# A change to a kernel

A Trainium2 kernel in raw Bass. Each change is traced through the code before it is run; then its result is given, and at the end why.

## The inputs

From the reference program:

~~~python
D_MODEL = 1024
BATCH = 1
SEQ = 256
DEPTH = 2
HEAD_DIM = 64
SCALE = HEAD_DIM ** -0.5
ROPE_THETA = 10000.0
NORM_EPS = 1e-5
BAND = 128
A_HEADS = 8
A_KV_HEADS = 2
A_GROUP = A_HEADS // A_KV_HEADS
CMP_BLOCK = 32
CMP_STRIDE = 16
CMP_HIDDEN = 256
SEL_BLOCK = 64
SEL_TOPK = 16
NSA_WINDOW = 512
NSA_QBLOCK = 64
N_BRANCH = 3
B_HEADS = 8
B_KV_HEADS = 2
B_GROUP = B_HEADS // B_KV_HEADS
B_WINDOW = 128
C_HEADS = 16
C_PATTERNS = ((128, 1), (512, 4), (2048, 16))
A_Q = A_HEADS * HEAD_DIM
A_KV = A_KV_HEADS * HEAD_DIM
A_GATES = A_HEADS * N_BRANCH
B_Q = B_HEADS * HEAD_DIM
B_KV = B_KV_HEADS * HEAD_DIM
EVEN_IN = A_Q + 6 * A_KV + A_GATES + B_Q + 2 * B_KV
EVEN_MIX = A_Q + B_Q
ODD_IN = 3 * C_HEADS * HEAD_DIM
ODD_MIX = C_HEADS * HEAD_DIM
FFN_HIDDEN = -(-8 * D_MODEL // (3 * 256)) * 256
N_EVEN = (DEPTH + 1) // 2
N_ODD = DEPTH // 2
D_HEAD = 64
GRID_W = 64
Q_BLOCK = 128
RMS_EPS = 1e-6
H_A = D_MODEL // (2 * D_HEAD)
WIN_R = 8
WIN_C = 16
H_B = D_MODEL // (2 * D_HEAD)
def setup_inputs(seed=0):
    out = dict(first_inputs(seed))
    for name, value in second_inputs(seed + 1).items():
        if name != "x":
            out[name + "_2"] = value
    return out
def setup_inputs(seed=0):
    import zlib
    import numpy as np
    out = dict(_drawn_inputs(seed))
    spreads = {}
    factors = {'attn_norm': 4.511,
     'final_norm': 2.747,
     'cmp_pe_k': 8.0,
     'cmp_pe_v': 7.512,
     'sinks': 6.771,
     'gq_a_2': 6.423,
     'gk_a_2': 6.609,
     'rpb_a_2': 3.394,
     'gq_b_2': 8.0,
     'gk_b_2': 8.0,
     'g_cq_2': 8.0,
     'g_ckv_2': 5.942,
     'gq_c_2': 8.0,
     'gk_c_2': 8.0,
     'gq_d_2': 13.576,
     'lam_q1_2': 36.768,
     'lam_k1_2': 64.0,
     'lam_q2_2': 2.699,
     'lam_k2_2': 37.957,
     'gk_d_2': 4.001,
     'g_sub_d_2': 8.0}
    for name, (base, spread) in spreads.items():
        noise = np.random.default_rng([zlib.crc32(name.encode()), seed]).standard_normal(out[name].shape)
        drawn = base * np.exp(spread * noise) if base else spread * noise
        out[name] = __import__('jax').numpy.asarray(drawn.astype(out[name].dtype))
    for name, factor in factors.items():
        out[name] = (out[name] * factor).astype(out[name].dtype)
    return out
~~~

## The kernel

This version passes the check below. Parts that the changes do not touch are left out, as marked.

~~~python
import numpy as np
import concourse.bass as bass
from concourse import mybir
from contextlib import ExitStack
F32 = mybir.dt.float32
F32R = mybir.dt.float32r
BF16 = mybir.dt.bfloat16
ALU = mybir.AluOpType
ACT = mybir.ActivationFunctionType
AX = mybir.AxisListType
P = 128
T = 256
NT = T // P
D = 1024
KT = D // P
# ... lines 16 to 75 left out
FIRST, LAST = {}, {}
# ... lines 77 to 84 left out
DENSE, _d = {}, 0
# ... lines 86 to 88 left out
    DENSE[_name] = _d
    _d += _n
OUTS = ("w_out_e", "w_out_o", "w_out_e_2", "w_out_o_2")
BANK = {d: 2 * (d % 2) for d in range(_d)}
# ... lines 93 to 148 left out
    elif _kind in ("HT", "KV", "CS", "CT"):
# ... lines 150 to 171 left out
DVE_1 = [("lo", 2, 0), ("lo", 2, 1), ("take", 0), ("lo", 2, 2), ("ROT", 0), ("take", 1), ("ROT", 1), ("lo", 2, 3),
# ... lines 173 to 180 left out
         ("ML", 5), ("lo", 6, 3), ("lo", 7, 0), ("ML", 6), ("ML", 7), ("lo", 7, 1), ("lo", 7, 2), ("lo", 7, 3)]
# ... lines 182 to 195 left out
ACT_2 = [("hi", 2, 0), ("hi", 2, 1), ("take", 0), ("SQ", "qa"), ("RR",), ("hi", 2, 2), ("hi", 2, 3), ("hi", 3, 0),
         ("take", 1), ("hi", 3, 1), ("SQ", "ka"), ("hi", 3, 2), ("hi", 3, 3), ("hi", 4, 0), ("hi", 4, 1), ("D", 0),
         ("take", 2), ("hi", 5, 0), ("hi", 5, 1), ("D", 2), ("E", 0, 0), ("E", 0, 1), ("take", 3), ("hi", 5, 2),
# ... lines 199 to 205 stand in the diff
         ("MH", 6), ("hi", 8, 0), ("MH", 7), ("hi", 8, 1), ("hi", 8, 2), ("hi", 8, 3)]
DVE_2 = [("RD",), ("GT",), ("lo", 2, 0), ("take", 0), ("lo", 2, 1), ("RED", "qa"), ("lo", 2, 2), ("lo", 2, 3), ("take", 1),
         ("SCL", "qa"), ("lo", 3, 0), ("lo", 3, 1), ("lo", 3, 2), ("RED", "ka"), ("take", 2), ("SCL", "ka"),
         ("lo", 3, 3), ("lo", 4, 0), ("lo", 4, 1), ("lo", 5, 0), ("X", 0, 0), ("X", 0, 1), ("lo", 5, 1), ("take", 3),
         ("D", 1), ("X", 1, 0), ("X", 1, 1), ("RED", "qb"), ("SC", 0, 0), ("D", 3), ("SC", 0, 1), ("take", 4),
# ... lines 211 to 220 stand in the diff
for _name, _n in [("norm3", 4), ("hidden1", 1), ("norm5", 4)]:
    number(_name, range(_n))
for _kind, *_at in PE_2:
    if _kind == "prep":
        number("prep2", _at)
    elif _kind == "T":
        number("attn2", (2 * _at[0] + _at[1],))
# ... lines 228 to 236 left out
        ("out", 0, 3)]
ACT_3 = [("take", 0), ("hi", 2, 0), ("LAMX",), ("hi", 2, 1), ("hi", 2, 2), ("hi", 2, 3), ("hi", 3, 0), ("hi", 3, 1),
         ("take", 1), ("SQ", "qd"), ("hi", 4, 0), ("LH", 0), ("hi", 5, 0), ("hi", 5, 1), ("hi", 5, 2), ("take", 2),
# ... lines 240 to 249 stand in the diff
         ("take", 1), ("LAMS",), ("lo", 3, 0), ("lo", 3, 1), ("RED", "qd"), ("LL", 0), ("lo", 4, 0), ("lo", 5, 0),
         ("SCL", "qd"), ("lo", 5, 1), ("take", 2), ("ROT", "qd"), ("RED", "kd"), ("lo", 5, 2), ("LL", 1),
         ("take", 3), ("D", 1), ("SCL", "kd"), ("take", 4), ("ROT", "kd"), ("KCAT",), ("lo", 5, 3), ("lo", 6, 0),
# ... lines 253 to 266 stand in the diff
        number("lora", _at)
    elif _kind == "prep":
        number("prep3", _at)
    elif _kind == "T":
        number("attn3", (2 * _at[0] + _at[1],))
NORM_HI = {"norm0": 0, "norm1": 4, "norm2": 8, "norm3": 12, "norm5": 16, "norm6": 20}
STAGES = ("attn0", "attn1", "attn2", "attn3")
INST0 = {"attn0": 0, "attn1": 24, "attn2": 40, "attn3": 56}
PAIR0 = {"attn0": 0, "attn1": 8, "attn2": 16, "attn3": 24}
# ... lines 276 to 289 left out
def net(nc, a, out):
    ctx = ExitStack()
    sems = {}
    def sem(name):
        if name not in sems:
            sems[name] = ctx.enter_context(nc.semaphore(name))
        return sems[name]
# ... lines 297 to 319 left out
    gb = place("gb", [P, D])
# ... lines 321 to 328 left out
    hA = place("hA", [P, NT, D])
# ... lines 330 to 345 left out
    ps = ctx.enter_context(nc.psum_tensor("ps", [P, 8, 512], F32))
    TB, OB, SUM = 4, 6, 3
# ... lines 348 to 361 left out
    gT = z[:, 4608:6656].rearrange("p (k t) -> p k t", k=KT)
    heads = lambda ap, w=HD: ap.rearrange("p t (h d) -> p t h d", d=w)
    kd = extra[:, 0:2560].rearrange("p (t h c d) -> p t h c d", t=NT, h=10, c=2)
# ... lines 365 to 385 left out
    odp = z[:, 0:1024].rearrange("p (f n) -> p f n", f=2)
# ... lines 387 to 395 left out
    gates = small[:, 200:248].rearrange("p (t h b) -> p t h b", t=NT, h=8)
    esink = small[:, 280:296].rearrange("p (h t) -> p h t", t=NT)
    lam = small[:, 296:300]
    cm, cden, cfac = small[:, 300:316], small[:, 316:332], small[:, 332:348]
# ... lines 400 to 405 stand in the diff
    kcT = small[:, 664:694]
    H1, KC, VC = OB + 1, 0, 64
    NORM_ORDER = {0: 0, 1: 1, 2: 2, 3: 3, 5: 4, 6: 5}
    NORM_EVENTS = {"ss": 4, "ms": 2, "rstd": 2, "h": 4}
    def norm_sem(what, k):
        return sem(f"norm4_{what}" if k == 4 else f"norm_{what}")
    def norm_at(what, k):
# ... lines 413 to 419 stand in the diff
    t_drained = [sem("t_drained_even"), sem("t_drained_odd")]
    t_hi = sem("t_hi")
    scores_ready, max_ready, exp_ready = sem("scores_ready"), sem("max_ready"), sem("exp_ready")
    probs_ready, pv_done = sem("probs_ready"), sem("pv_done")
    mix_prod, mix_hi, mix_lo = sem("mix_prod"), sem("mix_hi"), sem("mix_lo")
# ... lines 425 to 437 left out
        src = a[name][0][rows].rearrange("(k p) n -> p k n", p=P)
# ... lines 439 to 465 left out
        w, buf, lo = {"qp": (P, z0, 0), "qr": (P, hA, 0), "bq": (P, z0, 1304), "q": (P, z1, 0), "k": (P, z1, 1024),
                      "qa": (P, z2, 0), "ka": (P, z2, 512), "qb": (P, z2, 1536), "qd": (P, z3, 416),
                      "kd": (P, z3, 928), "qc": (MLA_D, lo_q, 0), "kc": (MLA_D, hA, 0)}[kind]
        return buf[:, t, lo + i * w:lo + (i + 1) * w]
    def pair_row(stage, kind, h):
        lo = HD * (h % 2)
        return reg[lo:lo + HD, BLOCK[stage][kind, h // 2], :]
    def dup_row(stage, kind, h, like):
        lo = HD * (like % 2)
# ... lines 475 to 536 left out
    def mix_tile(stage, p):
        k = p - PAIR0[stage]
        return k if stage != "attn3" else (k + 4) % 8
# ... lines 540 to 557 left out
    CHUNK_3 = {1: ("w_in_o_2", 1), 2: ("w_in_o_2", 2), 3: ("w_cq_b_2", 0), 4: ("w_ckv_b_2", 0), 5: ("w_in_o_2", 3),
# ... lines 559 to 579 left out
    def product_of(stage, p):
        k = p - PAIR0[stage]
        if stage == "attn2" and k < 4:
            return osum[:, k, :]
        lo = 1024 if stage == "attn2" else 0
        return tmp[:, lo + (p % 2) * T:lo + (p % 2) * T + T]
# ... lines 586 to 599 left out
    def _(sp):
# ... lines 601 to 603 left out
        for n in range(len(UNITS)):
# ... lines 605 to 608 left out
            if n >= RING:
                sp.wait_ge(units_used, n - RING + 1)
            for dst, src in unit_parts(n):
                sp.dma_start(dst, src).then_inc(slot_full[n % RING], 16)
        for c in range(2):
            for t in range(NT):
                sp.wait_ge(acc_free[t], DENSE["w_out_o_2"] + c + 1)
# ... lines 616 to 619 left out
    def _(pool):
# ... lines 621 to 645 left out
        g.memset(hA[:, :, 512:1024], 0.0).then_inc(sem("zeros"), 1)
        for t in range(NT):
            pool.wait_ge(acc_free[t], DENSE["w_in_e"] + 2)
# ... lines 649 to 667 left out
        def window(h):
# ... lines 669 to 676 left out
            pool.sem_inc(sem("bias_ready"), 1)
# ... lines 678 to 688 left out
        for what, at in POOL_2:
            if what == "POW":
# ... lines 691 to 693 left out
        for what, *at in POOL_3:
            if what == "POW" and at[0] == "lora":
                power("lora", lora_rs, lora_ss, 4)
            elif what == "POW":
                lo = AT_3[at[0]]
                power(at[0], hrs[:, lo:lo + 16], hss[:, lo:lo + 16], 16)
# ... lines 700 to 710 stand in the diff
        split_to = [0]
        def split(upto):
            for u in range(split_to[0], min(upto, len(UNITS))):
# ... lines 714 to 716 left out
                if u >= RING:
                    act.wait_ge(units_used, u - RING + 1)
                size = UNITS[u][3] * UNITS[u][4]
                n.activation(w_hi[:, u % RING, 0:size], w_raw[:, u % RING, 0:size], ACT.Copy).then_inc(hi_ready, 1)
            split_to[0] = max(split_to[0], min(upto, len(UNITS)))
        def load_gain(k, wait, dst=None):
# ... lines 723 to 726 left out
            act.dma_start(gb[:, :] if dst is None else dst, src.partition_broadcast(P))\
# ... lines 728 to 733 left out
        def high(k, t):
            for q in range(2):
                f = FILL[f"norm{k}", 2 * t + q]
                act.wait_ge(t_filled, f + 1)
                n.activation(norm_dst(hT_hi, 2 * t + q), ps[:, TB + f % 2, :].rearrange("p (b t) -> p b t", b=4),
                             ACT.Copy).then_inc(t_hi, 1)
# ... lines 740 to 750 left out
        def drain(stage, fills):
            for k in fills:
                f = FILL[stage, k]
                if f % 2 == 0:
                    act.wait_ge(t_filled, f + 1)
                    rows = MLA_D if stage == "prep3" and k >= 4 else P
                    n.activation(reg[0:rows, 2 * k:2 * k + 2, :].rearrange("p b t -> p (b t)"),
                                 ps[0:rows, TB, :], ACT.Copy).then_inc(t_drained[0], 1)
        def take(name, c, dst, dense=None, done=None):
            d = DENSE[name] + c if dense is None else dense
            act.wait_ge(units_used, done)
# ... lines 762 to 766 left out
            n.activation(dst[0][:, 0, lo:lo + w], ps[:, BANK[d], 0:w], ACT.Copy, scale=factor).then_inc(acc_free[0], 1)
# ... lines 768 to 771 left out
        def ffn(layer):
            split(LAST[f"gu{layer}", 0] + AHEAD)
            for t in range(NT):
                g = layer * FT + t
                if t:
                    act.wait_ge(units_used, LAST[f"gu{layer}", 0])
                else:
                    act.wait_ge(even_up, layer + 1)
                n.activation(silu_g[:, t, :], ps[:, t, 0:T], ACT.Silu).then_inc(silu_ready, 1)
# ... lines 781 to 785 left out
            for c in range(1, FT // 2):
# ... lines 787 to 789 left out
                n.activation(silu_g[:, :, :], gu_sum[:, :, 0, :], ACT.Silu).then_inc(silu_ready, 1)
                split(ahead + 2)
                act.wait_ge(hid32_ready, layer * (PAIRS + 2) + 2 + c)
                n.activation(hid_hi[:, 2 * c:2 * c + 2, :], hid32[:, :, :], ACT.Copy).then_inc(hid_hi_ready, 1)
# ... lines 794 to 796 left out
        def mix_high(stage, e):
# ... lines 798 to 801 left out
            elif stage == "attn3" and p - PAIR0[stage] < 4:
# ... lines 803 to 805 left out
                n.activation(od_sq_pair[:, k, :], ps[:, OB + p % 2, 0:T], ACT.Square).then_inc(mix_hi, 1)
                return
            else:
                act.wait_ge(mix_prod, prods(stage, p))
                src = product_of(stage, p)
            n.activation(mix_halves(stage)[0][:, mix_tile(stage, p), :], src, ACT.Copy).then_inc(mix_hi, 1)
        def high_raw(k, fill):
            f = FILL[f"norm{k}", fill]
            act.wait_ge(t_drained[f % 2], f // 2 + 1)
            n.activation(norm_dst(hT_hi, fill), raw_block(k, fill), ACT.Copy).then_inc(t_hi, 1)
# ... lines 816 to 848 left out
        def transposed(stage, j):
# ... lines 850 to 854 left out
            n.activation(probT[:, i % 4, 0:w], ps[:, TB + f % 2, 0:w], ACT.Copy).then_inc(t_drained[f % 2], 1)
# ... lines 856 to 866 left out
        def compressed_values():
# ... lines 868 to 871 left out
            n.activation(kcT, ps[:, b, KC:KC + 2 * CMP], ACT.Copy, scale=SCALE).then_inc(sem("kc_sb"), 1)
# ... lines 873 to 876 left out
        def heads_0():
            for what, *at in ACT_0:
# ... lines 879 to 884 left out
                elif what == "GEXP":
                    for t in range(NT):
                        act.wait_ge(acc_free[t], DENSE["w_in_e"] + 3)
                    n.activation(small[:, 200:248].rearrange("p (t n) -> p t n", t=2), z0[:, :, 1280:1304], ACT.Exp,
                                 scale=-1.0).then_inc(sem("gate_exp"), 1)
# ... lines 890 to 893 left out
                elif what == "H1":
                    act.wait_ge(units_used, LAST["cmp_v_w1", 0])
                    n.activation(h1, ps[:, H1, 0:256], ACT.Copy).then_inc(sem("h1"), 1)
                elif what == "HX":
                    act.wait_ge(t_filled, FILL["HT", 0] + 1)
                    n.activation(sig, ps[:, TB + FILL["HT", 0] % 2, 0:128], ACT.Exp, scale=-1.0).then_inc(sem("h1_exp"), 1)
# ... lines 900 to 909 left out
                elif what == "MH":
                    if at[0] == 0:
                        act.wait_ge(units_used, LAST["w_in_e", 4])
# ... lines 913 to 950 left out
        def square_final(t, c):
            act.wait_ge(acc_free[t], DENSE["down1"] + c + 1)
# ... lines 953 to 988 left out
        def squares_2(name):
            c, lo, hi, read = squared[name]
            for t in range(NT):
                act.wait_ge(acc_free[t], DENSE["w_in_e_2"] + c + 1)
# ... lines 993 to 1002 left out
        def sum_out(k):
            p = PAIR0["attn2"] + k
            act.wait_ge(pv_done, INST0["attn2"] + 2 * k + 2)
            act.wait_ge(t_filled, max(FILL["prep2", j] for j in range(4)) + 1)
            n.activation(osum[:, k, :], ps[:, OB + p % 2, 0:T], ACT.Copy).then_inc(sem("sums_out"), 1)
        def heads_2():
            for what, *at in ACT_2:
# ... lines 1010 to 1017 left out
                elif what == "E":
                    exponents("attn2", 2 * at[0] + at[1])
                elif what == "C":
                    transposed("attn2", 2 * at[0] + at[1])
                elif what == "OS":
# ... lines 1023 to 1034 stand in the diff
        projection_out("w_out_e_2")
        norm_out("w_out_e_2", 6)
        split(LAST["w_in_o_2", 0] + AHEAD)
        def take_3(c):
            act.wait_ge(units_used, LAST[CHUNK_3[c]] if c else LAST["w_in_o_2", 0])
            for d, buf, lo, w in dest_3(c):
                n.activation(buf[:, 0, lo:lo + w], ps[:, BANK[d], 0:w], ACT.Copy).then_inc(acc_free[0], 1)
        def squares_3(name):
            if name == "kc":
# ... lines 1044 to 1046 left out
            else:
                d = DENSE_3[{"qd": 1, "kd": 2, "qc": 3}[name]][-1]
                for t in range(NT):
                    act.wait_ge(acc_free[t], d + 1)
            n.activation(squares_of(name), heads_of(name), ACT.Square).then_inc(sem(name + "_sq"), 1)
        def drain_3(k):
# ... lines 1053 to 1055 left out
            n.activation(reg[0:rows, 2 * k:2 * k + 2, :].rearrange("p b t -> p (b t)"), ps[0:rows, TB + f % 2, :],
                         ACT.Copy).then_inc(t_drained[f % 2], 1)
        def heads_3():
            for what, *at in ACT_3:
# ... lines 1060 to 1066 left out
                elif what == "LH":
                    f = FILL["lora", at[0]]
                    act.wait_ge(t_filled, f + 1)
                    n.activation(lr_hi[:, 2 * at[0]:2 * at[0] + 2, :].rearrange("p b t -> p (b t)"),
                                 ps[:, TB + f % 2, :], ACT.Copy).then_inc(sem("lora_hi"), 1)
# ... lines 1072 to 1075 left out
                elif what == "E":
                    exponents("attn3", 2 * at[0] + at[1])
                elif what == "C":
                    transposed("attn3", 2 * at[0] + at[1])
                elif what == "OD":
                    if at[0] == 0:
# ... lines 1082 to 1097 stand in the diff
                    n.activation(hT_hi[:, 4 + 2 * hf:6 + 2 * hf, :].rearrange("p h t -> p (h t)"), odp[:, hf, :],
                                 ACT.Copy).then_inc(sem("od_hi"), 1)
                elif what == "MH":
                    mix_high("attn3", 2 * at[0] + 1)
# ... lines 1102 to 1104 left out
    def _(dve):
# ... lines 1106 to 1129 left out
        def scale(k, t, q, dst=None, g=None):
# ... lines 1131 to 1173 left out
        def wait_taken(name, count):
            for t in range(NT):
                dve.wait_ge(acc_free[t], DENSE[name] + count)
        def take(d, buf, lo, w, done):
            dve.wait_ge(units_used, done)
            k = {DENSE[name] + c: k for name, k in RAW_NORM.items() for c in range(5)}.get(d)
            if k is not None:
                dve.wait_ge(norm_sem("rstd", k), norm_at("rstd", k) + 2)
                v.tensor_scalar(buf[:, 1, lo:lo + w], ps[:, BANK[d] + 1, 0:w], rstd[:, 1:2], None, ALU.mult)\
                 .then_inc(acc_free[1], 1)
                return
            v.tensor_copy(buf[:, 1, lo:lo + w], ps[:, BANK[d] + 1, 0:w]).then_inc(acc_free[1], 1)
# ... lines 1186 to 1190 left out
        def add(name, t, c):
# ... lines 1192 to 1195 left out
            v.tensor_tensor(x[:, t, cols], x[:, t, cols], ps[:, BANK[d] + t, :], ALU.add)\
             .then_inc(acc_free[t], 1)
        def added(name, t):
            dve.wait_ge(acc_free[t], DENSE[name] + 2)
        def add_down(layer, t):
# ... lines 1201 to 1203 left out
            else:
                dve.wait_ge(units_used, LAST[name, FT - 1])
# ... lines 1206 to 1220 left out
        def ffn(layer):
# ... lines 1222 to 1231 left out
            for c in range(1, FT // 2):
                ahead = LAST[f"gu{layer}", c] + AHEAD
                dve.wait_ge(units_used, LAST[f"gu{layer}", c])
# ... lines 1235 to 1279 left out
        def heads_1():
            for what, *at in DVE_1:
# ... lines 1282 to 1285 left out
                elif what == "ROT":
# ... lines 1287 to 1291 left out
                elif what == "SC":
                    scaled("attn1", *at)
                elif what == "ML":
                    mix_low("attn1", 2 * at[0] + 1)
        def rope_1(c):
            wait_taken("w_qkv_o", c + 1)
            lo = COLS["w_qkv_o"][0][c][0]
            sec = heads(z1[:, :, lo:lo + 512])
            rotate(sec, [sec], rope_q if lo < 1024 else rope, 8, 32)
            dve.sem_inc(sem("qk1_ready"), 1)
# ... lines 1302 to 1308 stand in the diff
            else:
# ... lines 1310 to 1316 stand in the diff
                return
            src = product_of(stage, p) if gated(stage, e) else ps[:, OB + p % 2, 0:T]
            dve.wait_ge(mix_hi, p + 1)
            k = mix_tile(stage, p)
# ... lines 1321 to 1338 left out
        dve.sem_inc(sem("q0_ready"), 1)
# ... lines 1340 to 1379 left out
        def keys_0(chunks, at, row, ready):
            wait_taken("w_in_e", chunks)
            rotate(heads(z0[:, :, at:at + P]), [kd[:, :, row:row + 2, 0, :], kd[:, :, row:row + 2, 1, :]], rope, 2, 32)
            dve.sem_inc(sem(ready), 1)
        def queries_0(k):
# ... lines 1385 to 1387 left out
            dve.sem_inc(sem("bq_ready"), 1)
        def maximum_0(p, h):
# ... lines 1390 to 1394 left out
            elif h:
# ... lines 1396 to 1398 left out
                dve.sem_inc(max_ready, 2)
                v.tensor_tensor(esink[:, k:k + 2, :], negm[:, i:i + 2, :],
                                bc(sinks[:, k:k + 2].unsqueeze(2), [P, 2, 2]), ALU.add).then_inc(sem("sink_shift"), 1)
# ... lines 1402 to 1494 left out
        def projection_out(name, index, k, eps):
            split(LAST[name, 1] + AHEAD)
            dve.wait_ge(units_used, LAST[name, 0])
# ... lines 1498 to 1506 left out
            dve.wait_ge(units_used, LAST[name, 1])
# ... lines 1508 to 1524 left out
        def tokens_gained(t):
            if t == 0:
                dve.wait_ge(sem("gain4_in"), 16)
            for c in range(2):
                cols = slice(c * 512, c * 512 + 512)
                v.tensor_tensor(hA[:, t, cols], x[:, t, cols], gb[:, cols], ALU.mult).then_inc(sem("x_gained"), 1)
        def stats_both(t):
# ... lines 1532 to 1534 left out
            dve.sem_inc(norm_sem("ms", 4), 1)
# ... lines 1536 to 1554 left out
        def head_stats(name, at, H, w, src):
            dve.sem_inc(sem(name + "_in"), 1)
# ... lines 1557 to 1563 left out
        def head_scale(name, at, H, w, src, g=None):
# ... lines 1565 to 1603 left out
        def scale_2(name):
            if name == "qa":
                head_scale("qa", 0, 8, HD, qa, gain("gq_a_2"))
                dve.sem_inc(sem("qa_ready"), 1)
            elif name == "ka":
                head_scale("ka", 16, 8, HD, ka, gain("gk_a_2"))
                dve.sem_inc(sem("ka_ready"), 1)
# ... lines 1611 to 1614 left out
        def rotate_2(name, k):
            if name == "qb":
                half = qb[:, :, 4 * k:4 * k + 4, :]
                rotate_axial(half, [half], 0, 1, 4)
                dve.sem_inc(sem("qb_ready"), 1)
            else:
                rotate_axial(kb, [kb_dup[:, :, :, 0, :], kb_dup[:, :, :, 1, :]], 2, 3, 2)
                dve.sem_inc(sem("kb_ready"), 1)
        def heads_2():
            for what, *at in DVE_2:
# ... lines 1625 to 1639 left out
                elif what == "ROT":
                    rotate_2(*at)
                elif what == "D":
                    drain_2(at[0])
                elif what == "X":
# ... lines 1645 to 1650 stand in the diff
                    for b in range(2):
                        g = 4 * (at[0] - 5) + 2 * b
                        sums = ps[:, BANK[DENSE["gate_e"]] + b, :].rearrange("p (k t) -> p k t", k=2)
                        v.tensor_tensor(gT[:, g:g + 2, :], sums, bc(rstd_row.unsqueeze(1), [P, 2, T]), ALU.mult)\
                         .then_inc(acc_free[b], 1)
# ... lines 1656 to 1660 left out
                elif what == "MP":
                    mix_product("attn2", 2 * at[0] + 1)
                elif what == "ML":
                    mix_low("attn2", 2 * at[0] + 1)
# ... lines 1665 to 1667 left out
        def lora_stats():
            for t in range(NT):
                dve.wait_ge(acc_free[t], DENSE["w_in_o_2"] + 1)
            for t in range(NT):
                for k, (lo, w) in enumerate(((0, 256), (256, 128))):
                    link(v.tensor_tensor_reduce(out=tmp[:, 0:w], in0=z3[:, t, lo:lo + w], in1=z3[:, t, lo:lo + w],
                                                scale=1.0 / w, scalar=0.0, op0=ALU.mult, op1=ALU.add,
# ... lines 1675 to 1684 left out
        def lambda_dots():
            for k in range(2):
                link(v.tensor_tensor_reduce(out=tmp[:, 0:HD], in0=gain(f"lam_q{k + 1}_2"), in1=gain(f"lam_k{k + 1}_2"),
                                            scale=1.0, scalar=0.0, op0=ALU.mult, op1=ALU.add,
                                            accum_out=ldot[:, k:k + 1]))
            dve.sem_inc(sem("lam_dots"), 1)
# ... lines 1691 to 1701 left out
        def keys_c():
            for t in range(NT):
                dve.wait_ge(acc_free[t], DENSE["w_ckv_b_2"] + 2)
            v.tensor_copy(kcat[:, :, :, 0:64], lo_kv.rearrange("p t (h d) -> p t h d", d=128)[:, :, :, 0:64])
            link(v.tensor_copy(kcat[:, :, :, 64:96], bc(z3[:, :, 384:416].unsqueeze(2), [P, NT, 8, 32])))
            dve.sem_inc(sem("kcat"), 1)
# ... lines 1708 to 1718 left out
        def rotate_3(name):
# ... lines 1720 to 1722 left out
            dve.sem_inc(sem(name + "_ready"), 1)
# ... lines 1724 to 1729 left out
        def heads_3():
            for what, *at in DVE_3:
# ... lines 1732 to 1757 left out
                elif what == "ROT":
# ... lines 1759 to 1761 left out
                elif what == "D":
                    drain_3(at[0])
                elif what == "X":
# ... lines 1765 to 1775 stand in the diff
                     .then_inc(sem("od_ms"), 1)
                elif what == "DG":
                    dve.wait_ge(sem("od_rstd"), 1)
                    for hf in range(2):
                        v.tensor_tensor(od_sq[:, hf, :].rearrange("p (k c) -> p k c", c=P),
                                        bc(ident.unsqueeze(1), [P, 4, P]),
                                        bc(od_rstd[:, 4 * hf:4 * hf + 4].unsqueeze(2), [P, 4, P]), ALU.mult)\
                         .then_inc(sem("od_diag"), 1)
                elif what == "ON":
                    hf = at[0]
                    dve.wait_ge(sem("od_gated"), 1)
                    dve.wait_ge(sem("od_factor"), hf + 1)
                    v.scalar_tensor_tensor(out=odp[:, hf, :], in0=odp[:, hf, :], scalar=gsub[:, 0:1],
                                           in1=ps[:, OF[hf], :], op0=ALU.mult, op1=ALU.mult)\
                     .then_inc(sem("od_normed"), 1)
                elif what == "OL":
                    hf = at[0]
                    dve.wait_ge(sem("od_hi"), hf + 1)
                    hi_, lo_ = (b[:, 4 + 2 * hf:6 + 2 * hf, :].rearrange("p h t -> p (h t)") for b in (hT_hi, hT_lo))
                    v.tensor_tensor(lo_, odp[:, hf, :], hi_.bitcast(F32), ALU.subtract).then_inc(sem("od_done"), 1)
                elif what == "MP":
                    mix_product("attn3", 2 * at[0] + 1)
                elif what == "ML":
                    mix_low("attn3", 2 * at[0] + 1)
# ... lines 1800 to 1802 left out
    def _(pe):
# ... lines 1804 to 1819 left out
        def norm_tile(k, t):
            if k == 0:
                pe.wait_ge(sem(f"x{t}_in"), 16)
            elif k == 5:
                pe.wait_ge(acc_free[t], DENSE["down1"] + 2)
# ... lines 1825 to 1846 left out
        def unit(name, c, dense, n, lhs=(hT_hi, hT_lo), tiles=KT, ready=None):
# ... lines 1848 to 1851 left out
            for t in range(NT):
                if n == 0 and dense >= 2:
                    pe.wait_ge(acc_free[t], taken_before(dense))
# ... lines 1855 to 1861 left out
            ins.then_inc(units_used, 1)
        def first_chunk(name, k):
            d = DENSE[name]
            for t in range(NT):
                if d >= 2:
                    pe.wait_ge(acc_free[t], taken_before(d))
                for u in range(FIRST[name, 0], LAST[name, 0]):
# ... lines 1869 to 1878 left out
                    if t:
                        ins.then_inc(units_used, 1)
        def wide_unit(name, widths, dense, lhs, tiles, k):
# ... lines 1882 to 1885 left out
            for c, (lo, w) in enumerate(widths):
                d = dense + c
                for t in range(NT):
                    if kk == 0:
                        pe.wait_ge(acc_free[t], taken_before(d))
# ... lines 1891 to 1893 left out
            ins.then_inc(units_used, 1)
        def gate_unit(name, c, dense, k):
            u = FIRST[name, c] + k
            if k == 0:
                for t in range(NT):
                    pe.wait_ge(acc_free[t], taken_before(dense))
# ... lines 1900 to 1912 left out
            ins.then_inc(units_used, 1)
        def ffn(layer):
            for t in range(NT):
                for u in range(FIRST[f"gu{layer}", 0], LAST[f"gu{layer}", 0]):
# ... lines 1917 to 1925 left out
                    if t:
                        ins.then_inc(units_used, 1)
# ... lines 1928 to 2145 left out
        def heads_0():
            for what, *at in PE_0:
                if what == "unit":
                    unit("w_in_e", at[0], DENSE["w_in_e"] + at[0], at[1])
                elif what == "out":
                    for kk in range(2 * at[1], 2 * at[1] + 2):
                        pe.wait_ge(mix_lo, lows(PAIR0["attn0"] + kk))
# ... lines 2153 to 2158 left out
                elif what == "S":
                    if at[0] == 0:
                        for t in range(NT):
                            pe.wait_ge(acc_free[t], DENSE["w_in_e"] + 2)
                    for k in {0: (0, 1, 2, 3, 6), 2: (7,), 8: (8, 10), 10: (9,)}.get(at[0], ()):
                        emptied(FILL["prep0", k])
                    if at[0] == 8:
                        for t in range(NT):
                            pe.wait_ge(acc_free[t], DENSE["w_in_e"] + 5)
# ... lines 2168 to 2170 left out
                elif what == "PV":
                    if at[0] == 1:
                        pe.wait_ge(sem("h1"), 1)
                    if at[0] == 2:
                        for t in range(NT):
                            pe.wait_ge(acc_free[t], DENSE["w_in_e"] + 3)
# ... lines 2177 to 2190 left out
        def project_out(name, stage, norm=None):
            def ready(kk):
                pe.wait_ge(mix_lo, lows(PAIR0[stage] + kk))
# ... lines 2194 to 2196 left out
            for t in range(NT):
                pe.wait_ge(acc_free[t], taken_before(d))
                for u in range(FIRST[name, 1], LAST[name, 1]):
# ... lines 2200 to 2207 left out
                    if t:
                        ins.then_inc(units_used, 1)
# ... lines 2210 to 2218 left out
        def heads_2():
            for what, *at in PE_2:
# ... lines 2221 to 2229 left out
                elif what == "out":
                    for kk in range(2 * at[1], 2 * at[1] + 2):
                        pe.wait_ge(mix_lo, lows(PAIR0["attn2"] + kk))
# ... lines 2233 to 2238 left out
                elif what == "S":
                    if at[0] in (0, 4):
                        for t in range(NT):
                            pe.wait_ge(acc_free[t], DENSE["w_in_e_2"] + at[0] // 2 + 3)
# ... lines 2243 to 2247 left out
                elif what == "PV":
                    if at[0] == 0:
                        pe.wait_ge(sem("factor_row"), 1)
# ... lines 2251 to 2265 left out
        def unit_of_3(c, k):
            if c in (1, 2, 5):
                name, i = CHUNK_3[c]
                unit(name, i, DENSE_3[c][0], k)
            elif c == 3:
                emptied(FILL["lora", 0])
                wide_unit("w_cq_b_2", cut(0, 768), DENSE["w_cq_b_2"], (lr_hi, lr_lo), 2, k)
            elif c == 4:
                emptied(FILL["lora", 1])
                wide_unit("w_ckv_b_2", cut(0, 1024), DENSE["w_ckv_b_2"], (lr_hi[:, 2:3, :], lr_lo[:, 2:3, :]), 1, k)
            else:
                gate_unit("w_in_o_2", c - 2, DENSE["gate_o"] + c - 6, k)
# ... lines 2278 to 2290 stand in the diff
                 .then_inc(sem("od_factor"), 1)
        def out_unit(k):
            if k == 0:
# ... lines 2294 to 2296 left out
            else:
                for p in range(2 * k, 2 * k + 2):
                    pe.wait_ge(mix_lo, lows(PAIR0["attn3"] + p))
            unit("w_out_o_2", 0, DENSE["w_out_o_2"], k)
        def heads_3():
            for what, *at in PE_3:
# ... lines 2303 to 2306 left out
                elif what == "prep":
                    pe.wait_ge(sem(("qd", "kd", "qc", "qc", "kc", "kc")[at[0] // 2] + "_ready"), 1)
                    transpose_blocks("prep3", at)
                elif what == "S":
                    p = at[0]
                    if p == 0:
                        for t in range(NT):
                            pe.wait_ge(acc_free[t], DENSE["w_ckv_b_2"] + 2)
# ... lines 2315 to 2319 left out
                elif what == "PV":
                    if at[0] == 0:
                        for t in range(NT):
                            pe.wait_ge(acc_free[t], DENSE["w_in_o_2b"] + 1)
# ... lines 2324 to 2333 left out
def rotation(angles, signs, scale=1.0):
# ... lines 2335 to 2383 left out
~~~

## The check

Each version is built for the chip and then run in the instruction-level simulator with its race detector on. The run must end, and the outputs must be finite and agree with the reference within bounds. A version can fail by a data race, a semaphore race, a deadlock, NaN or inf, wrong values, a read of memory that it has not written, or a refusal by the build. The simulator fills memory that was never written with NaN and refuses most reads of bytes that still belong to an earlier tile. The race detector takes semaphore waits and drains, with what follows from them, as order. Queue order serves between TensorE's matmuls and transposes, except in the row-tile case below; on another engine it does not order a compute instruction's write after an earlier compute instruction's read, whatever the distance. It also counts as data races, when nothing orders them, two engines on one PSUM bank and 32-partition quadrant, reads included; two matmuls from different row tiles of one tiling mode into one bank and quadrant; and two Pool instructions in which different Q7 cores both read or both write the same 16 partitions, the cores being counted from each operand's start partition. A wait on an engine's compute instruction covers its earlier compute instructions. Most reads of SBUF or PSUM bytes last written under another tensor's name are refused, padding included.

## Change 1, to the kernel above

~~~diff
--- before.py
+++ after.py
@@ -199,7 +199,7 @@
          ("SQ", "qb"), ("take", 4), ("hi", 5, 3), ("SQ", "kb"), ("E", 1, 0), ("E", 1, 1), ("hi", 6, 0), ("hi", 6, 1),
          ("hi", 6, 2), ("hi", 6, 3), ("C", 0, 0), ("E", 2, 0), ("C", 0, 1), ("hi", 7, 0), ("D", 6),
          ("E", 2, 1), ("C", 1, 0), ("hi", 7, 1), ("hi", 7, 2), ("OS", 0), ("C", 1, 1), ("D", 4), ("E", 3, 0),
-         ("E", 3, 1), ("C", 2, 0), ("hi", 7, 3), ("E", 4, 0), ("E", 4, 1), ("C", 2, 1), ("SILU",),
+         ("E", 3, 1), ("C", 2, 0), ("hi", 7, 3), ("TH", 0), ("E", 4, 0), ("E", 4, 1), ("C", 2, 1), ("TH", 1),
          ("E", 5, 0), ("E", 5, 1), ("OS", 1), ("C", 3, 0), ("C", 3, 1), ("MH", 0), ("MH", 1), ("OS", 2), ("E", 6, 0),
          ("E", 6, 1), ("OS", 3), ("C", 4, 0), ("C", 4, 1), ("MH", 2), ("C", 5, 0), ("C", 5, 1), ("MH", 3),
          ("E", 7, 0), ("E", 7, 1), ("C", 6, 0), ("MH", 4), ("MH", 5), ("C", 6, 1), ("C", 7, 0), ("C", 7, 1),
@@ -211,10 +211,10 @@
          ("lo", 5, 2), ("X", 2, 0), ("RED", "kb"), ("lo", 5, 3), ("SC", 1, 0), ("SC", 1, 1), ("SCL", "kb"),
          ("ROT", "kb", 0), ("X", 2, 1), ("SCL", "qb"), ("lo", 6, 0), ("lo", 6, 1), ("gt", 5), ("ROT", "qb", 0),
          ("ROT", "qb", 1), ("X", 3, 0), ("SC", 2, 0), ("X", 3, 1), ("SC", 2, 1), ("lo", 6, 2), ("X", 4, 0),
-         ("lo", 6, 3), ("SC", 3, 0), ("X", 4, 1), ("SC", 3, 1), ("gt", 6), ("lo", 7, 0), ("SC", 4, 0),
+         ("lo", 6, 3), ("SC", 3, 0), ("X", 4, 1), ("SC", 3, 1), ("GM", 0), ("gt", 6), ("lo", 7, 0), ("SC", 4, 0),
          ("X", 5, 0), ("X", 5, 1), ("D", 5), ("SC", 4, 1), ("MP", 0), ("lo", 7, 1), ("SC", 5, 0), ("MP", 1),
          ("X", 6, 0), ("ML", 0), ("ML", 1), ("X", 6, 1), ("SC", 5, 1), ("lo", 7, 2), ("SC", 6, 0), ("MP", 2),
-         ("MP", 3), ("X", 7, 0), ("X", 7, 1), ("ML", 2), ("SC", 6, 1), ("ML", 3), ("MP", 4), ("MP", 5), ("SC", 7, 0),
+         ("MP", 3), ("X", 7, 0), ("X", 7, 1), ("ML", 2), ("SC", 6, 1), ("ML", 3), ("GM", 1), ("MP", 4), ("MP", 5), ("SC", 7, 0),
          ("SC", 7, 1), ("ML", 4), ("ML", 5), ("lo", 7, 3), ("MP", 6), ("MP", 7), ("ML", 6), ("ML", 7), ("lo", 8, 0),
          ("lo", 8, 1), ("lo", 8, 2), ("lo", 8, 3)]
 POOL_2 = [("POW", "qa"), ("POW", "ka"), ("POW", "qb"), ("POW", "kb")]
@@ -240,10 +240,10 @@
          ("SQ", "kd"), ("LH", 1), ("hi", 5, 3), ("take", 3), ("take", 4), ("SQ", "qc"), ("D", 0), ("hi", 6, 0),
          ("SQ", "kc"), ("hi", 6, 1), ("D", 2), ("E", 0, 0), ("E", 0, 1), ("hi", 6, 2), ("take", 5), ("C", 0, 1),
          ("hi", 6, 3), ("hi", 7, 0), ("E", 1, 0), ("E", 1, 1), ("E", 2, 0), ("hi", 7, 1), ("D", 6), ("OD", 0),
-         ("E", 2, 1), ("D", 4), ("gt", 6, 0), ("hi", 7, 2), ("C", 1, 1), ("E", 3, 0), ("D", 8), ("E", 3, 1),
+         ("E", 2, 1), ("TH", 0), ("D", 4), ("hi", 7, 2), ("C", 1, 1), ("E", 3, 0), ("D", 8), ("E", 3, 1),
          ("hi", 7, 3), ("D", 10), ("hi", 8, 0), ("E", 4, 0), ("C", 2, 1), ("hi", 8, 1), ("E", 4, 1), ("hi", 8, 2),
          ("OD", 1), ("hi", 8, 3), ("OD", 2), ("C", 3, 1), ("E", 5, 0), ("E", 5, 1), ("C", 4, 0), ("hi", 9, 0),
-         ("hi", 9, 1), ("C", 4, 1), ("OD", 3), ("E", 6, 0), ("gt", 7, 0), ("E", 6, 1), ("SILU",), ("C", 5, 0),
+         ("hi", 9, 1), ("C", 4, 1), ("OD", 3), ("E", 6, 0), ("TH", 1), ("E", 6, 1), ("C", 5, 0),
          ("C", 5, 1), ("E", 7, 0), ("E", 7, 1), ("C", 6, 0), ("C", 6, 1), ("OH", 0), ("C", 7, 0), ("MH", 4),
          ("OH", 1), ("C", 7, 1), ("MH", 5), ("MH", 6), ("hi", 9, 2), ("MH", 7), ("hi", 9, 3)]
 DVE_3 = [("GT",), ("take", 0), ("LAMD",), ("lo", 2, 0), ("LS",), ("lo", 2, 1), ("lo", 2, 2), ("LSC",), ("lo", 2, 3),
@@ -253,14 +253,14 @@
          ("RED", "kc"), ("RED", "qc"), ("X", 0, 0), ("X", 0, 1), ("SCL", "kc"), ("SC", 0, 0), ("D", 3), ("SC", 0, 1),
          ("take", 5), ("X", 1, 0), ("lo", 6, 1), ("SCL", "qc"), ("X", 1, 1), ("GN", "qc"), ("lo", 6, 2),
          ("ROT", "qc"), ("X", 2, 0), ("lo", 6, 3), ("SC", 1, 0), ("X", 2, 1), ("SC", 1, 1), ("GN", "kc"),
-         ("gt", 6, 1), ("lo", 7, 0), ("ROT", "kc"), ("X", 3, 0), ("D", 5), ("X", 3, 1), ("SC", 2, 0), ("lo", 7, 1),
+         ("gt", 6), ("lo", 7, 0), ("ROT", "kc"), ("X", 3, 0), ("D", 5), ("X", 3, 1), ("SC", 2, 0), ("lo", 7, 1),
          ("SC", 2, 1), ("D", 9), ("X", 4, 0), ("SC", 3, 0), ("SC", 3, 1), ("X", 4, 1), ("SC", 4, 0), ("lo", 7, 2),
          ("SC", 4, 1), ("X", 5, 0), ("lo", 7, 3), ("X", 5, 1), ("lo", 8, 0), ("SC", 5, 0), ("SC", 5, 1), ("X", 6, 0),
-         ("X", 6, 1), ("gt", 7, 1), ("D", 7), ("D", 11), ("SC", 6, 0), ("ODMS",), ("SC", 6, 1), ("DG",), ("X", 7, 0),
-         ("X", 7, 1), ("MP", 4), ("ON", 0), ("SC", 7, 0), ("ON", 1), ("SC", 7, 1), ("OL", 0), ("MP", 5), ("ML", 4),
+         ("X", 6, 1), ("gt", 7, 1), ("D", 7), ("D", 11), ("SC", 6, 0), ("ODMS",), ("gt", 7, 0), ("SC", 6, 1), ("DG",), ("X", 7, 0),
+         ("X", 7, 1), ("ODG",), ("MP", 4), ("ON", 0), ("SC", 7, 0), ("ON", 1), ("SC", 7, 1), ("OL", 0), ("MP", 5), ("ML", 4),
          ("OL", 1), ("lo", 8, 1), ("lo", 8, 2), ("MP", 6), ("ML", 5), ("lo", 8, 3), ("lo", 9, 0), ("ML", 6),
          ("MP", 7), ("ML", 7), ("lo", 9, 1), ("lo", 9, 2), ("lo", 9, 3)]
-POOL_3 = [("POW", "lora"), ("POW", "qd"), ("POW", "kd"), ("POW", "kc"), ("POW", "qc"), ("ODP",), ("ODG",)]
+POOL_3 = [("POW", "lora"), ("POW", "qd"), ("POW", "kd"), ("POW", "kc"), ("POW", "qc"), ("ODP",)]
 number("norm6", range(4))
 for _kind, *_at in PE_3:
     if _kind == "F":
@@ -400,6 +400,9 @@
     od_rstd = small[:, 696:704]
     cexp = small[:, 352:592]
     ss_final, ms_final, rstd_final, ms_both = small[:, 704:708], small[:, 708:710], small[:, 710:712], small[:, 712:714]
+    gate_th3 = gb[:, :].rearrange("p (b n) -> p b n", b=2)
+    gate_ps = ps[:, BANK[DENSE["gate_o"]]:BANK[DENSE["gate_o"]] + 2, :]
+    gate_tanh = hA[:, :, :].rearrange("p t (k n) -> p (t k) n", n=T)
     diag_row, rstd_row = tab("masks")[:, 0:T], tab("masks")[:, T:2 * T]
     nsink, ldot = small[:, 592:600], small[:, 600:602]
     h1k = small[:, 604:664].rearrange("p (f n) -> p f n", f=2)
@@ -413,7 +416,6 @@
         return 0 if k == 4 else (NORM_ORDER[k] - (what == "h") * (1 + (k == 6))) * NORM_EVENTS[what]
     slot_full = [sem(f"slot_full_{s}") for s in range(RING)]
     hi_ready, lo_ready = sem("hi_ready"), sem("lo_ready")
-    gates_ready = sem("gates_ready")
     units_used = sem("units_used")
     acc_free = [sem("acc_free_0"), sem("acc_free_1")]
     t_filled = sem("t_filled")
@@ -700,11 +702,6 @@
             elif what == "ODP":
                 pool.wait_ge(sem("od_ms"), 1)
                 g.tensor_tensor(od_rstd, od_rstd, halfs[:, 0:8], ALU.pow).then_inc(sem("od_rstd"), 1)
-            elif what == "ODG":
-                pool.wait_ge(gates_ready, 1)
-                pool.wait_ge(mix_hi, PAIR0["attn3"] + 4)
-                g.tensor_tensor(odp, odp, gT[:, 4:8, :].rearrange("p (f h) t -> p f (h t)", f=2), ALU.mult)\
-                 .then_inc(sem("od_gated"), 1)
     @block.scalar
     def _(act):
         n = nc.scalar
@@ -1023,12 +1020,13 @@
                     sum_out(at[0])
                 elif what == "RR":
                     act.wait_ge(sem("factor_sum"), 1)
-                    n.activation(rstd_row, ps[:, OB + 1, 0:T], ACT.Copy).then_inc(sem("factor_row"), 1)
-                elif what == "SILU":
+                    n.activation(rstd_row, ps[:, OB + 1, 0:T], ACT.Copy, scale=0.5).then_inc(sem("factor_row"), 1)
+                elif what == "TH":
                     for t in range(NT):
-                        act.wait_ge(acc_free[t], DENSE["gate_e"] + 2)
-                    every = gT[:, :, :].rearrange("p k t -> p (k t)")
-                    n.activation(every, every, ACT.Silu).then_inc(sem("gates2_ready"), 1)
+                        act.wait_ge(acc_free[t], DENSE["gate_e"] + at[0] + 1)
+                    g = 4 * at[0]
+                    n.activation(gate_tanh[:, g:g + 4, :], gT[:, g:g + 4, :], ACT.Tanh)\
+                     .then_inc(sem("gates2_tanh"), 1)
                 elif what == "MH":
                     mix_high("attn2", 2 * at[0] + 1)
         heads_2()
@@ -1082,16 +1080,14 @@
                         act.wait_ge(sem("kcat"), 1)
                         act.wait_ge(t_filled, max(FILL["prep3", k] for k in range(4)) + 1)
                     mix_high("attn3", 2 * at[0] + 1)
-                elif what == "gt":
-                    c = at[0] - 6
-                    act.wait_ge(units_used, LAST[CHUNK_3[at[0]]])
-                    n.activation(gT[:, 4 * c:4 * c + 2, :].rearrange("p b t -> p (b t)"),
-                                 ps[:, BANK[DENSE["gate_o"]], :], ACT.Copy).then_inc(acc_free[0], 1)
-                elif what == "SILU":
-                    for t in range(NT):
-                        act.wait_ge(acc_free[t], DENSE["gate_o"] + 2)
-                    every = gT[:, :, :].rearrange("p k t -> p (k t)")
-                    n.activation(every, every, ACT.Silu).then_inc(gates_ready, 1)
+                elif what == "TH":
+                    act.wait_ge(units_used, LAST[CHUNK_3[6 + at[0]]])
+                    if at[0]:
+                        for t in range(NT):
+                            act.wait_ge(acc_free[t], DENSE["gate_o"] + 1)
+                    for b in (1, 0):
+                        n.activation(gate_th3[:, b, :], gate_ps[:, b, :], ACT.Tanh, scale=0.5)\
+                         .then_inc(sem("gates3_tanh"), 1)
                 elif what == "OH":
                     hf = at[0]
                     act.wait_ge(sem("od_normed"), hf + 1)
@@ -1302,7 +1298,11 @@
         def mix_product(stage, e):
             p = inst_pair(stage, e)
             src = ps[:, OB + p % 2, 0:T]
-            dve.wait_ge(sem("gates2_ready") if stage == "attn2" else gates_ready, 1)
+            if stage == "attn2":
+                dve.wait_ge(sem("gates2_ready"), mix_tile(stage, p) // 4 + 1)
+            else:
+                for t in range(NT):
+                    dve.wait_ge(acc_free[t], DENSE["gate_o"] + 1)
             if 16 <= p < 20:
                 dve.wait_ge(sem("sums_out"), p - 15)
                 src = product_of(stage, p)
@@ -1310,7 +1310,8 @@
                 dve.wait_ge(pv_done, INST0[stage] + e + 1)
             if p >= 22 and prods(stage, p) > 2:
                 dve.wait_ge(mix_lo, lows(p) - 2)
-            v.tensor_tensor(product_of(stage, p), src, gT[:, mix_tile(stage, p), :], ALU.mult).then_inc(mix_prod, 1)
+            v.scalar_tensor_tensor(out=product_of(stage, p), in0=src, scalar=1.0 if stage == "attn2" else 0.5,
+                                   in1=gT[:, mix_tile(stage, p), :], op0=ALU.mult, op1=ALU.mult).then_inc(mix_prod, 1)
         def mix_low(stage, e):
             p = inst_pair(stage, e)
             if 24 <= p < 28:
@@ -1645,6 +1646,12 @@
                     maximum("attn2", 2 * at[0] + at[1])
                 elif what == "SC":
                     scaled("attn2", *at)
+                elif what == "GM":
+                    dve.wait_ge(sem("gates2_tanh"), at[0] + 1)
+                    g = 4 * at[0]
+                    v.scalar_tensor_tensor(out=gT[:, g:g + 4, :], in0=gate_tanh[:, g:g + 4, :], scalar=1.0,
+                                           in1=gT[:, g:g + 4, :], op0=ALU.add, op1=ALU.mult)\
+                     .then_inc(sem("gates2_ready"), 1)
                 elif what == "gt":
                     dve.wait_ge(units_used, LAST["w_in_e_2", at[0]])
                     dve.wait_ge(sem("factor_row"), 1)
@@ -1765,11 +1772,23 @@
                     maximum("attn3", 2 * at[0] + at[1])
                 elif what == "SC":
                     scaled("attn3", *at)
+                elif what == "gt" and at[0] == 6:
+                    for t in (1, 0):
+                        dve.wait_ge(sem("gates3_tanh"), 2 - t)
+                        v.scalar_tensor_tensor(out=gT[:, 2 * t:2 * t + 2, :].rearrange("p k n -> p (k n)"),
+                                               in0=gate_th3[:, t, :], scalar=1.0, in1=gate_ps[:, t, :], op0=ALU.add,
+                                               op1=ALU.mult).then_inc(acc_free[t], 1)
                 elif what == "gt":
-                    c = at[0] - 6
-                    dve.wait_ge(units_used, LAST[CHUNK_3[at[0]]])
-                    v.tensor_copy(gT[:, 4 * c + 2:4 * c + 4, :].rearrange("p b t -> p (b t)"),
-                                  ps[:, BANK[DENSE["gate_o"]] + 1, :]).then_inc(acc_free[1], 1)
+                    b = at[1]
+                    dve.wait_ge(sem("gates3_tanh"), 4 - b)
+                    dve.wait_ge(mix_hi, PAIR0["attn3"] + 4)
+                    v.scalar_tensor_tensor(out=odp[:, b, :], in0=gate_ps[:, b, :], scalar=0.5, in1=odp[:, b, :],
+                                           op0=ALU.mult, op1=ALU.mult).then_inc(acc_free[b], 1)
+                elif what == "ODG":
+                    for t in range(NT):
+                        dve.wait_ge(acc_free[t], DENSE["gate_o"] + 2)
+                    v.scalar_tensor_tensor(out=odp, in0=gate_th3, scalar=1.0, in1=odp, op0=ALU.add, op1=ALU.mult)\
+                     .then_inc(sem("od_gated"), 1)
                 elif what == "ODMS":
                     dve.wait_ge(sem("od_sum"), 1)
                     v.tensor_scalar(od_rstd, ps[:, SUM, 0:8], 1.0 / P, EPS_2, ALU.mult, ALU.add)\
@@ -2278,13 +2297,13 @@
         def od_sums():
             pe.wait_ge(sem("ones_in"), 1)
             pe.wait_ge(mix_hi, PAIR0["attn3"] + 4)
-            for t in range(NT):
-                pe.wait_ge(acc_free[t], DENSE["gate_o"] + 2)
+            pe.wait_ge(acc_free[1], DENSE["gate_o"] + 2)
             for k in range(8):
                 ins = m.matmul(ps[:, SUM, k:k + 1], od_sq[:, k // 4, P * (k % 4):P * (k % 4) + P], ones[:, 0:1],
                                start=True, stop=True)
             ins.then_inc(sem("od_sum"), 1)
         def od_factors():
+            pe.wait_ge(acc_free[0], DENSE["gate_o"] + 2)
             for hf in range(2):
                 pe.wait_ge(sem("od_diag"), hf + 1)
                 m.matmul(ps[:, OF[hf], :], ones[:, :], od_sq[:, hf, :], start=True, stop=True)\
~~~

### Trace

1. Hunks in order.
- ACT_2: `("SILU",)` becomes `("TH", 0)` and `("TH", 1)`.
- DVE_2: adds `("GM", 0)` before `("gt", 6)` and `("GM", 1)` before `("MP", 4)`.
- ACT_3: `gt 6,0`, `gt 7,0` and SILU become TH 0 (now before `D 4`) and TH 1.
- DVE_3: `gt 6` whole, `gt 7,1`, `gt 7,0`, `ODG`. POOL_3 loses ODG.
- Names: `gate_th3` on `gb`, `gate_ps` on two PSUM banks, `gate_tanh` on `hA`. `gates_ready` and the Pool ODG body are removed.
- `rstd_row` is scaled by 0.5. TH bodies use `gates2_tanh` and `gates3_tanh`.
- `mix_product`: new waits and a `scalar_tensor_tensor`. GM, gt and ODG get DVE bodies.
- `od_sums` waits on `acc_free[1]` only; `od_factors` gains the wait on `acc_free[0]`.

2. Arithmetic, attn2. With r the row factor, `rstd_row` is r/2, so gt writes gT = g/2. TH writes tanh(g/2). GM writes (tanh(g/2)+1)·g/2, which is silu(g). The product uses scalar 1.0. No second printed reader of `rstd_row` would see the half. Values agree.

3. Arithmetic, attn3. TH uses `scale=0.5` on the raw gate. gt 6 writes gT = (tanh+1)·g, and `mix_product` multiplies by 0.5: silu(g)·src. For chunk 7, gt makes 0.5·g·odp and ODG multiplies by (tanh+1), again silu(g)·odp. Layout: old gT tiles 4c+0..1 came from the first bank and 4c+2..3 from the second. New gt 6 puts bank t in tiles 2t..2t+1, and gt 7 pairs bank b with `odp[:, b, :]`, the same as old `gT[:, 4:8]` split by f. `mix_tile` for pairs 28..31 gives (k+4)%8 = 0..3, exactly the gT tiles still written.

4. Shapes and legality. `gb` is 1024 columns, viewed 2×512; `gate_ps` slices are 512. `hA` is 2×1024, viewed as 8 tiles of 256, and TH uses four. Does a DVE instruction take two PSUM tensors? gt 6 has `gate_th3` in SBUF and `gate_ps` in PSUM. gt 7 has PSUM and odp. The attn3 product has ps and gT. ODG and GM are all SBUF. The Trainium skill (PSUM page) permits one PSUM tensor input, so each is legal.

5. attn2 waits. gt 5 increments each `acc_free[b]` once; TH 0 waits for gate_e+1 on both. GM 0 waits `gates2_tanh` 1, GM 1 waits 2. `mix_tile // 4 + 1` gives 1 for MP 0..3 and 2 for MP 4..7; GM 1 precedes MP 4. Each in-place GM write follows the ACT read through the tanh semaphore, and products follow GM by a wait.

6. Can GM 0 stall DVE for ever? Before TH 0 ACT needs E 3,1 (X 3,1 is earlier on DVE), C 2,0 (SC 2,0 is earlier) and `hi 7,3`. The last needs unit (7,3)−RING used, while `lo 7,0` comes after GM 0. How large is RING? In ACT_3, `hi 9,1` precedes E 6,0, whereas `out_unit(0)` needs much later exponents. With four units per output chunk, `hi 9,1` may not depend on 8,0 in code that passes, so RING is at least 6. Then `hi 7,3` needs at most 6,1, whose low half is already issued. The wait is reachable. TH 1 needs gt 6, just after GM 0, and C 2,1 with SC 2,1 earlier; GM 1 is then met.

7. `hA` in attn2. `tokens_gained` fills it for norm4, and ACT reads it. TH 0's wait for gt 5 comes after SC 1,1 on DVE, which follows a wait for exponents that ACT issues after those reads, so that data is dead. GM's read ends before `gates2_ready`, which later MPs wait for, so norm6 writes come after. Views on `hA` such as a possible home of `osum` or the squares are left out; none printed places one there in this stage.

8. `gb` in attn3. norm6's gain is consumed before its units; TH 0 waits for chunk 6, which follows. After `w_out_o_2` SP waits on `acc_free` and stores, so no later gain is shown needing `gb`. Where `od_sq` lives is left out.

9. gates3 counts. TH 0 raises 1 (bank b=1), then 2 (b=0). gt 6 loops t=1 waiting 1, t=0 waiting 2: right. TH 1 waits gate_o+1 on both, which closes the overwrite of `gb` after gt 6's reads, and raises 3 and 4. gt 7,1 waits 4−1=3, gt 7,0 waits 4. While DVE reads the upper bank, ACT may read the lower one; different banks, so there is no conflict. The chunk 7 unit's `taken_before` covers both gt 6 reads, and these follow the tanh reads.

10. Deadlock in attn3. TH 0 follows E 2,1, whose X 2,1 is before gt 6 on DVE; `lo 6,3` and `hi 6,3` are earlier too. It now precedes `D 4`: could PE need fill 4 drained before finishing chunk 6? PE_3's order is left out, so this is not decided by the page; no printed line shows such a need. TH 1 stands after E 6,0, X 6,0 is before gt 7,1, and `lo 7,3` is earlier. OD 3, giving mix_hi 28, is before TH 1. That part completes.

11. Bank reuse. SUM is 3. `od_sums` waits `acc_free[1]` at gate_o+2, raised by gt 7,1, and both readers of the upper bank have ended. gt 7,1 is before ODMS, so no cycle. gt 7,0 comes between ODMS and DG; `od_factors` waits for `acc_free[0]` after that, while `od_diag` follows ODMS through `od_ms`. Is bank 2 still protected from factor writes? Yes, by that added line. That the gate pair is banks 2 and 3 fits the old joint wait.

12. Removed Pool ODG. Its waits were `gates_ready` and mix_hi 28. The latter moved to both gt 7 pieces, covering ACT's part in odp. ODG waits gate_o+2 on both, which orders it behind the gt 7 writes. ON waits `od_gated`. The attn3 products wait gate_o+1, where gT tiles 0..3 are finished. `acc_free[0]` moving from ACT to DVE stays ordered, since PE's chunk 6 waited for the former takes.

13. Weighing. No printed line yields a fault. The riskiest new access is TH 1 overwriting `gb`, closed by `act.wait_ge(acc_free[t], DENSE["gate_o"] + 1)`. Remaining doubts are hidden aliases of `hA` and `gb`, and PE's order around `D 4`. The forecast is a pass.

Verdict before the run: it passes the check (chance of passing: 79 in 100).

### Result

The version passed the check. It also gave the right result on a Trainium2 chip.

## Why change 1 passed

A near version failed with a data race:

~~~text
PsumBankConflict: PSUM bank conflict (core 0): DVE READ(ps) and the earlier Activation READ(ps) both use PSUM bank 2, partitions 0-31, and nothing orders them: the earlier instruction is Activation instruction #677 and engine DVE is only synchronized with Activation instructions through #674.
Prior Instruction I-2571 : ACT Activation wait:S[acc_free_1]>=37 out=[dt.float32@gb_58_set:[[1024, 128], [1, 1024]]] in=[dt.float32@ps_set+1024:[[4096, 128], [1, 1024]], 0, 0.5, 0] func=ActivationFunctionType.Tanh  update:S[gates3_tanh]++1
[cut]
~~~

From that version to this one (the hunks that bear on the fault; 3 others are left out):

~~~diff
--- before.py
+++ after.py
@@ -257,6 +257,6 @@
          ("SC", 2, 1), ("D", 9), ("X", 4, 0), ("SC", 3, 0), ("SC", 3, 1), ("X", 4, 1), ("SC", 4, 0), ("lo", 7, 2),
          ("SC", 4, 1), ("X", 5, 0), ("lo", 7, 3), ("X", 5, 1), ("lo", 8, 0), ("SC", 5, 0), ("SC", 5, 1), ("X", 6, 0),
-         ("X", 6, 1), ("gt", 7), ("D", 7), ("D", 11), ("SC", 6, 0), ("ODMS",), ("SC", 6, 1), ("ODG",), ("DG",), ("X", 7, 0),
-         ("X", 7, 1), ("MP", 4), ("ON", 0), ("SC", 7, 0), ("ON", 1), ("SC", 7, 1), ("OL", 0), ("MP", 5), ("ML", 4),
+         ("X", 6, 1), ("gt", 7, 1), ("D", 7), ("D", 11), ("SC", 6, 0), ("ODMS",), ("gt", 7, 0), ("SC", 6, 1), ("DG",), ("X", 7, 0),
+         ("X", 7, 1), ("ODG",), ("MP", 4), ("ON", 0), ("SC", 7, 0), ("ON", 1), ("SC", 7, 1), ("OL", 0), ("MP", 5), ("ML", 4),
          ("OL", 1), ("lo", 8, 1), ("lo", 8, 2), ("MP", 6), ("ML", 5), ("lo", 8, 3), ("lo", 9, 0), ("ML", 6),
          ("MP", 7), ("ML", 7), ("lo", 9, 1), ("lo", 9, 2), ("lo", 9, 3)]
@@ -1086,5 +1086,7 @@
                         for t in range(NT):
                             act.wait_ge(acc_free[t], DENSE["gate_o"] + 1)
-                    n.activation(gate_th3, gate_ps, ACT.Tanh, scale=0.5).then_inc(sem("gates3_tanh"), 1)
+                    for b in (1, 0):
+                        n.activation(gate_th3[:, b, :], gate_ps[:, b, :], ACT.Tanh, scale=0.5)\
+                         .then_inc(sem("gates3_tanh"), 1)
                 elif what == "OH":
                     hf = at[0]
@@ -1772,17 +1774,18 @@
                     scaled("attn3", *at)
                 elif what == "gt" and at[0] == 6:
-                    dve.wait_ge(sem("gates3_tanh"), 1)
-                    for t in range(NT):
+                    for t in (1, 0):
+                        dve.wait_ge(sem("gates3_tanh"), 2 - t)
                         v.scalar_tensor_tensor(out=gT[:, 2 * t:2 * t + 2, :].rearrange("p k n -> p (k n)"),
                                                in0=gate_th3[:, t, :], scalar=1.0, in1=gate_ps[:, t, :], op0=ALU.add,
                                                op1=ALU.mult).then_inc(acc_free[t], 1)
                 elif what == "gt":
-                    dve.wait_ge(units_used, LAST[CHUNK_3[at[0]]])
+                    b = at[1]
+                    dve.wait_ge(sem("gates3_tanh"), 4 - b)
                     dve.wait_ge(mix_hi, PAIR0["attn3"] + 4)
-                    v.scalar_tensor_tensor(out=odp, in0=gate_ps, scalar=0.5, in1=odp, op0=ALU.mult, op1=ALU.mult)\
-                     .then_inc(sem("od_gate"), 1)
+                    v.scalar_tensor_tensor(out=odp[:, b, :], in0=gate_ps[:, b, :], scalar=0.5, in1=odp[:, b, :],
+                                           op0=ALU.mult, op1=ALU.mult).then_inc(acc_free[b], 1)
                 elif what == "ODG":
-                    dve.wait_ge(sem("od_gate"), 1)
-                    dve.wait_ge(sem("gates3_tanh"), 2)
+                    for t in range(NT):
+                        dve.wait_ge(acc_free[t], DENSE["gate_o"] + 2)
                     v.scalar_tensor_tensor(out=odp, in0=gate_th3, scalar=1.0, in1=odp, op0=ALU.add, op1=ALU.mult)\
                      .then_inc(sem("od_gated"), 1)
~~~

The place most easily broken is chunk 7's gate. ACT reads `gate_ps` for `Tanh` and DVE reads the same banks for the product with `odp`. In the near version the `gt` branch waited only on `units_used` and `mix_hi`. The first covers PE's matmuls and the second ACT's earlier `mix_high` work, so neither covers the second tanh. Its operand `ps_set+1024` with 1024 elements spans banks 2 and 3. The message names that `Tanh` as Activation #677, has DVE synchronized only through #674, and calls both accesses reads. The DVE reader is likely the `gt` product, as the message shows no DVE instruction.

The rule is in the check's statement and in the Trainium skill's PSUM page: two engines on one bank and quadrant must be ordered, reads against reads included. That page measured ScalarE and VectorE reads colliding on trn2, with wrong data.

Here ACT runs `for b in (1, 0)` and increments `gates3_tanh` after each bank. DVE waits `dve.wait_ge(sem("gates3_tanh"), 4 - b)`: 3 for bank 3, 4 for bank 2. DVE may therefore read bank 3 while ACT reads bank 2. `gt 6` has the same protection through `2 - t`, with `gate_o` + 1 on both `acc_free` holding back TH 1. In `od_sums`, `acc_free[1]` at `gate_o` + 2 frees bank 3, where `SUM` lies.

The trace in hindsight. The forecast was right. Step 9 decided it: the counts 1, 2, 3, 4 and the waits 1, 2, 3, 4 agree on recount, and it states that DVE and ACT may be on different banks only. Step 11 covers the handover to PE. Step 6's bound on `RING` rests on left-out lines for `out_unit(0)`. Step 7's and step 8's remarks on aliases of `hA` and `gb`, and step 10's on PE's order around `D 4`, rest on left-out lines. The simulator's pass settles these open doubts for the checker: no deadlock and no reported race. The separate chip run gave the right result.

To carry over. When two engines both read one PSUM bank and quadrant, as in a gate split into a ScalarE tanh and a VectorE product, check that the second reader is ordered after the first, for example by a wait on the first reader's own semaphore for that bank, since a wait on the matmuls that filled the bank alone does not order the two reads.
